# Finer expert-gather batches (two rows instead of four) with a gather lead of two batches, a separately sized diagonal ring and a rescaled interleaving schedule

A Trainium2 kernel in raw Bass, reviewed for correctness before it was run.

## The reference

~~~python
import math
import jax, jax.numpy as jnp
from jax import lax
import numpy as np
D_MODEL = 1024
BATCH = 1
SEQ = 512
DEPTH = 2
CHUNK = 64
RMS_EPS = 1e-6
SSM_GROUP = 16
SSM_WIDTH = D_MODEL // 4
SSM_GROUPS = SSM_WIDTH // SSM_GROUP
SSM_STATE = 64
GMLP_HEADS = 4
GMLP_HEAD_DIM = 64
GMLP_WIDTH = GMLP_HEADS * GMLP_HEAD_DIM
GMLP_BLOCK = 128
ATT_HEADS = 8
ATT_HEAD_DIM = 64
ATT_WIDTH = ATT_HEADS * ATT_HEAD_DIM
KV_RANK = 128
IDX_HEADS = 4
IDX_DIM = 64
TOPK_MAX = 256
Q_BLOCK = 128
MIX_WIDTH = SSM_WIDTH + GMLP_WIDTH + ATT_WIDTH
IN_SIZES = (SSM_WIDTH, GMLP_WIDTH, GMLP_WIDTH, ATT_WIDTH, KV_RANK, IDX_HEADS * IDX_DIM, IDX_DIM, IDX_HEADS)
IN_WIDTH = sum(IN_SIZES)
IN_SPLITS = [sum(IN_SIZES[:i + 1]) for i in range(len(IN_SIZES) - 1)]
PEER_HEADS = 8
PEER_KEY_DIM = 128
PEER_N_KEYS = 128
PEER_N_EXPERTS = PEER_N_KEYS * PEER_N_KEYS
PEER_TOPK = 16
PEER_TOKEN_BLOCK = 128
kernel_name = "hybrid_s5_gmlp_dsa_peer_adaln"
def rms_norm(x, g):
    xf = x.astype(jnp.float32)
    y = xf * lax.rsqrt(jnp.mean(xf * xf, axis=-1, keepdims=True) + RMS_EPS)
    return (y * g.astype(jnp.float32)).astype(x.dtype)
def ssm_mixer(u, a_re_log, a_im, b_re, b_im, c_re, c_im, d_skip, log_dt, w_glu, b_glu):
    f32 = jnp.float32
    Bsz, L, _ = u.shape
    uf = u.astype(f32)
    ug = uf.reshape(Bsz, L, SSM_GROUPS, SSM_GROUP)
    lam_re = -jnp.exp(a_re_log.astype(f32))
    lam_im = a_im.astype(f32)
    dt = jnp.exp(log_dt.astype(f32))[:, None]
    mag = jnp.exp(lam_re * dt)
    abar_re = mag * jnp.cos(lam_im * dt)
    abar_im = mag * jnp.sin(lam_im * dt)
    den = lam_re * lam_re + lam_im * lam_im
    p = abar_re - 1.0
    q = abar_im
    f_re = (p * lam_re + q * lam_im) / den
    f_im = (q * lam_re - p * lam_im) / den
    br = b_re.astype(f32)
    bi = b_im.astype(f32)
    bb_re = f_re[..., None] * br - f_im[..., None] * bi
    bb_im = f_re[..., None] * bi + f_im[..., None] * br
    bu_re = jnp.einsum('gph,blgh->blgp', bb_re, ug)
    bu_im = jnp.einsum('gph,blgh->blgp', bb_im, ug)
    a_re_t = jnp.broadcast_to(abar_re, bu_re.shape)
    a_im_t = jnp.broadcast_to(abar_im, bu_re.shape)
    def combine(left, right):
        a1r, a1i, b1r, b1i = left
        a2r, a2i, b2r, b2i = right
        return (a1r * a2r - a1i * a2i,
                a1r * a2i + a1i * a2r,
                a2r * b1r - a2i * b1i + b2r,
                a2r * b1i + a2i * b1r + b2i)
    _, _, s_re, s_im = lax.associative_scan(combine, (a_re_t, a_im_t, bu_re, bu_im), axis=1)
    y = (jnp.einsum('ghp,blgp->blgh', c_re.astype(f32), s_re)
         - jnp.einsum('ghp,blgp->blgh', c_im.astype(f32), s_im))
    y = y.reshape(Bsz, L, SSM_WIDTH) + d_skip.astype(f32) * uf
    yg = jax.nn.gelu(y)
    out = yg * jax.nn.sigmoid(yg @ w_glu.astype(f32) + b_glu.astype(f32))
    return out.astype(u.dtype)
def gmlp_mixer(u, v, w_sp, b_sp):
    Bsz, L, _ = u.shape
    nb = L // GMLP_BLOCK
    vf = v.reshape(Bsz, nb, GMLP_BLOCK, GMLP_HEADS, GMLP_HEAD_DIM).astype(jnp.float32)
    mu = jnp.mean(vf, axis=-1, keepdims=True)
    var = jnp.mean(jnp.square(vf - mu), axis=-1, keepdims=True)
    vn = ((vf - mu) * lax.rsqrt(var + RMS_EPS)).astype(v.dtype)
    chunk_id = jnp.arange(GMLP_BLOCK) // CHUNK
    mask = chunk_id[:, None] >= chunk_id[None, :]
    w = jnp.where(mask[None], w_sp, 0.0)
    mixed = jnp.einsum('hts,bnshd->bnthd', w, vn) + b_sp.T[None, None, :, :, None]
    out = u.reshape(Bsz, nb, GMLP_BLOCK, GMLP_HEADS, GMLP_HEAD_DIM) * mixed
    return out.reshape(Bsz, L, GMLP_WIDTH)
def dsa_mixer(q, c_kv, q_idx, k_idx, w_idx, w_uk, w_uv):
    f32 = jnp.float32
    Bsz, L = q.shape[0], q.shape[1]
    topk = min(TOPK_MAX, L // 4)
    nqb = L // Q_BLOCK
    slopes = jnp.exp2(-8.0 * (jnp.arange(ATT_HEADS, dtype=f32) + 1.0) / ATT_HEADS)
    q_abs = jnp.einsum('blhd,hdr->blhr', q, w_uk) * (ATT_HEAD_DIM ** -0.5)
    w_scaled = w_idx * (IDX_HEADS ** -0.5)
    key_chunk = jnp.arange(L) // CHUNK
    b_ix = jnp.arange(Bsz)[:, None, None]
    def to_blocks(a):
        return jnp.moveaxis(a.reshape((Bsz, nqb, Q_BLOCK) + a.shape[2:]), 1, 0)
    def block_fn(args):
        qa, qi, wi, qpos = args
        s = jnp.einsum('bthd,bsd->bths', qi, k_idx) * (IDX_DIM ** -0.5)
        score = jnp.einsum('bth,bths->bts', wi, jax.nn.relu(s)).astype(f32)
        adm = key_chunk[None, :] <= (qpos // CHUNK)[:, None]
        score = jnp.where(adm[None], score, -jnp.inf)
        sel_score, sel = lax.top_k(score, topk)
        valid = jnp.isfinite(sel_score)
        kv = c_kv[b_ix, sel]
        logits = jnp.einsum('bthr,btkr->bthk', qa, kv).astype(f32)
        dist = jnp.abs(qpos[None, :, None] - sel).astype(f32)
        logits = logits - slopes[None, None, :, None] * dist[:, :, None, :]
        logits = jnp.where(valid[:, :, None, :], logits, -jnp.inf)
        probs = jax.nn.softmax(logits, axis=-1).astype(kv.dtype)
        return jnp.einsum('bthk,btkr->bthr', probs, kv)
    qpos_blocks = jnp.arange(L).reshape(nqb, Q_BLOCK)
    o = lax.map(block_fn, (to_blocks(q_abs), to_blocks(q_idx), to_blocks(w_scaled), qpos_blocks))
    o = jnp.moveaxis(o, 0, 1).reshape(Bsz, L, ATT_HEADS, KV_RANK)
    out = jnp.einsum('blhr,hrd->blhd', o, w_uv)
    return out.reshape(Bsz, L, ATT_WIDTH)
def peer_ffn(h, w_q, sub_k1, sub_k2, peer_u, peer_v):
    f32 = jnp.float32
    Bsz, L, D = h.shape
    half = PEER_KEY_DIM // 2
    q = (h @ w_q).reshape(Bsz, L, PEER_HEADS, 2, half)
    s1 = jnp.einsum('blhd,nd->blhn', q[..., 0, :], sub_k1).astype(f32)
    s2 = jnp.einsum('blhd,nd->blhn', q[..., 1, :], sub_k2).astype(f32)
    v1, i1 = lax.top_k(s1, PEER_TOPK)
    v2, i2 = lax.top_k(s2, PEER_TOPK)
    ncand = PEER_TOPK * PEER_TOPK
    cand = (v1[..., :, None] + v2[..., None, :]).reshape(Bsz, L, PEER_HEADS, ncand)
    cand_idx = (i1[..., :, None] * PEER_N_KEYS + i2[..., None, :]).reshape(Bsz, L, PEER_HEADS, ncand)
    top_s, pos = lax.top_k(cand, PEER_TOPK)
    experts = jnp.take_along_axis(cand_idx, pos, axis=-1)
    gates = jax.nn.softmax(top_s, axis=-1).astype(h.dtype)
    n_tok = Bsz * L
    nb = n_tok // PEER_TOKEN_BLOCK
    hk = PEER_HEADS * PEER_TOPK
    hb = h.reshape(nb, PEER_TOKEN_BLOCK, D)
    eb = experts.reshape(nb, PEER_TOKEN_BLOCK, hk)
    gb = gates.reshape(nb, PEER_TOKEN_BLOCK, hk)
    def block_fn(args):
        hx, e, g = args
        act = jax.nn.gelu(jnp.einsum('tkd,td->tk', peer_u[e], hx))
        return jnp.einsum('tk,tkd->td', g * act, peer_v[e])
    out = lax.map(block_fn, (hb, eb, gb))
    return out.reshape(Bsz, L, D)
def setup_inputs(seed: int = 0) -> dict:
    key = jax.random.key(seed)
    ks = iter(jax.random.split(key, 40))
    D = D_MODEL
    NL = DEPTH
    def nrm(shape, scale):
        return jax.random.normal(next(ks), shape, jnp.float32) * scale
    x = nrm((BATCH, SEQ, D), 1.0)
    c = nrm((BATCH, D), 1.0)
    norm1_g = 1.0 + nrm((NL, D), 0.02)
    norm2_g = 1.0 + nrm((NL, D), 0.02)
    w_mod = nrm((NL, D, 6 * D), 0.5 * D ** -0.5)
    b_mod = nrm((NL, 6 * D), 0.02)
    w_in = nrm((NL, D, IN_WIDTH), D ** -0.5)
    ssm_a_re_log = math.log(0.5) + nrm((NL, SSM_GROUPS, SSM_STATE), 0.01)
    ssm_a_im = math.pi * jnp.arange(SSM_STATE, dtype=jnp.float32)[None, None, :] + nrm((NL, SSM_GROUPS, SSM_STATE), 0.01)
    ssm_b_re = nrm((NL, SSM_GROUPS, SSM_STATE, SSM_GROUP), (2 * SSM_GROUP) ** -0.5)
    ssm_b_im = nrm((NL, SSM_GROUPS, SSM_STATE, SSM_GROUP), (2 * SSM_GROUP) ** -0.5)
    ssm_c_re = nrm((NL, SSM_GROUPS, SSM_GROUP, SSM_STATE), 2.0 * SSM_STATE ** -0.5)
    ssm_c_im = nrm((NL, SSM_GROUPS, SSM_GROUP, SSM_STATE), 2.0 * SSM_STATE ** -0.5)
    ssm_d = nrm((NL, SSM_WIDTH), 0.5)
    ssm_log_dt = jax.random.uniform(next(ks), (NL, SSM_GROUPS), jnp.float32, math.log(1e-3), math.log(1e-1))
    ssm_w_glu = nrm((NL, SSM_WIDTH, SSM_WIDTH), SSM_WIDTH ** -0.5)
    ssm_b_glu = nrm((NL, SSM_WIDTH), 0.02)
    gmlp_w_sp = nrm((NL, GMLP_HEADS, GMLP_BLOCK, GMLP_BLOCK), 0.05)
    gmlp_b_sp = 1.0 + nrm((NL, GMLP_HEADS, GMLP_BLOCK), 0.02)
    kv_norm_g = 1.0 + nrm((NL, KV_RANK), 0.02)
    w_uk = nrm((NL, ATT_HEADS, ATT_HEAD_DIM, KV_RANK), KV_RANK ** -0.5)
    w_uv = nrm((NL, ATT_HEADS, KV_RANK, ATT_HEAD_DIM), KV_RANK ** -0.5)
    w_out = nrm((NL, MIX_WIDTH, D), MIX_WIDTH ** -0.5)
    peer_w_q = nrm((NL, D, PEER_HEADS * PEER_KEY_DIM), D ** -0.5)
    peer_k1 = nrm((NL, PEER_N_KEYS, PEER_KEY_DIM // 2), (PEER_KEY_DIM // 2) ** -0.5)
    peer_k2 = nrm((NL, PEER_N_KEYS, PEER_KEY_DIM // 2), (PEER_KEY_DIM // 2) ** -0.5)
    peer_u = nrm((NL, PEER_N_EXPERTS, D), D ** -0.5)
    peer_v = nrm((NL, PEER_N_EXPERTS, D), 0.3)
    final_g = 1.0 + nrm((D,), 0.02)
    return {"x": x, "c": c, "norm1_g": norm1_g, "norm2_g": norm2_g, "w_mod": w_mod, "b_mod": b_mod,
            "w_in": w_in, "ssm_a_re_log": ssm_a_re_log, "ssm_a_im": ssm_a_im, "ssm_b_re": ssm_b_re,
            "ssm_b_im": ssm_b_im, "ssm_c_re": ssm_c_re, "ssm_c_im": ssm_c_im, "ssm_d": ssm_d,
            "ssm_log_dt": ssm_log_dt, "ssm_w_glu": ssm_w_glu, "ssm_b_glu": ssm_b_glu,
            "gmlp_w_sp": gmlp_w_sp, "gmlp_b_sp": gmlp_b_sp, "kv_norm_g": kv_norm_g, "w_uk": w_uk,
            "w_uv": w_uv, "w_out": w_out, "peer_w_q": peer_w_q, "peer_k1": peer_k1, "peer_k2": peer_k2,
            "peer_u": peer_u, "peer_v": peer_v, "final_g": final_g}
def reference(x, c, norm1_g, norm2_g, w_mod, b_mod, w_in, ssm_a_re_log, ssm_a_im, ssm_b_re, ssm_b_im,
              ssm_c_re, ssm_c_im, ssm_d, ssm_log_dt, ssm_w_glu, ssm_b_glu, gmlp_w_sp, gmlp_b_sp,
              kv_norm_g, w_uk, w_uv, w_out, peer_w_q, peer_k1, peer_k2, peer_u, peer_v, final_g):
    Bsz, L, _ = x.shape
    c_act = jax.nn.silu(c)
    for l in range(DEPTH):
        mod = c_act @ w_mod[l] + b_mod[l]
        sh1, sc1, g1, sh2, sc2, g2 = jnp.split(mod[:, None, :], 6, axis=-1)
        h = rms_norm(x, norm1_g[l]) * (1.0 + sc1) + sh1
        proj = h @ w_in[l]
        u_a, u_b, v_b, q, ckv, qi, ki, wi = jnp.split(proj, IN_SPLITS, axis=-1)
        y_a = ssm_mixer(u_a, ssm_a_re_log[l], ssm_a_im[l], ssm_b_re[l], ssm_b_im[l], ssm_c_re[l],
                        ssm_c_im[l], ssm_d[l], ssm_log_dt[l], ssm_w_glu[l], ssm_b_glu[l])
        y_b = gmlp_mixer(u_b, v_b, gmlp_w_sp[l], gmlp_b_sp[l])
        y_c = dsa_mixer(q.reshape(Bsz, L, ATT_HEADS, ATT_HEAD_DIM), rms_norm(ckv, kv_norm_g[l]),
                        qi.reshape(Bsz, L, IDX_HEADS, IDX_DIM), ki, wi, w_uk[l], w_uv[l])
        mix = jnp.concatenate([y_a, y_b, y_c], axis=-1)
        x = x + g1 * (mix @ w_out[l])
        h = rms_norm(x, norm2_g[l]) * (1.0 + sc2) + sh2
        x = x + g2 * peer_ffn(h, peer_w_q[l], peer_k1[l], peer_k2[l], peer_u[l], peer_v[l])
    return rms_norm(x, final_g)
_drawn_inputs = setup_inputs
def setup_inputs(seed=0):
    import zlib
    import numpy as np
    out = dict(_drawn_inputs(seed))
    spreads = {}
    factors = {'norm2_g': 4.541,
     'ssm_a_re_log': 64.0,
     'ssm_a_im': 3.188,
     'ssm_b_re': 3.951,
     'ssm_b_im': 4.426,
     'ssm_c_re': 11.869,
     'ssm_c_im': 10.66,
     'ssm_log_dt': 3.597,
     'ssm_w_glu': 5.136,
     'ssm_b_glu': 24.69,
     'gmlp_b_sp': 7.116,
     'kv_norm_g': 7.329,
     'final_g': 19.527}
    for name, (base, spread) in spreads.items():
        noise = np.random.default_rng([zlib.crc32(name.encode()), seed]).standard_normal(out[name].shape)
        drawn = base * np.exp(spread * noise) if base else spread * noise
        out[name] = __import__('jax').numpy.asarray(drawn.astype(out[name].dtype))
    for name, factor in factors.items():
        out[name] = (out[name] * factor).astype(out[name].dtype)
    return out
~~~

## The kernel before

This version passed the check below.

Parts that the change does not touch are left out, as marked.

~~~python
import math
from contextlib import ExitStack
import concourse.bass as bass
from concourse import mybir
F32 = mybir.dt.float32
I32 = mybir.dt.int32
U32 = mybir.dt.uint32
ALU = mybir.AluOpType
ACT = mybir.ActivationFunctionType
AXX = mybir.AxisListType.X
D = 1024
T = 128
SEQ = 512
NB = SEQ // T
DEPTH = 2
KT = D // 128
EPS = 1e-6
IN_W = 1732
AH, AHD, RANK = 8, 64, 128
IH = 4
TOPK = 128
PH, PK, NKEY = 8, 16, 128
HK = PH * PK
NEXP = NKEY * NKEY
NR = 8
GB = 4
NBAT = HK // GB
AHEAD = NR // GB
NEG = -1e30
GONE = -3e38
GELU_A, GELU_S = 0.044715, math.sqrt(2.0 / math.pi)
C_V, C_Q, C_CKV, C_QI, C_KI, C_WI = 512, 768, 1280, 1408, 1664, 1728
GROUPS = [(0, 512), (512, 512), (1024, 512), (1536, IN_W - 1536)]
SHIFT1, SCALE1, GATE1, SHIFT2, SCALE2, GATE2 = range(6)
PACE = {
    "start": [3], "projected": [4, 5, 6, 7], "states": [8], "gated": [9],
    "picked": [10 + (r + 1) * 6 // 16 for r in range(16)],
    "heads": [16 + (3 * h + 1) // 4 for h in range(8)],
    "values": [22], "x1": [23], "h2": [25], "queries": [25],
    "routing": [26, 27, 28, 28, 29, 30],
}
def upto(stage, i=0):
    return PACE[stage][i]
NAMES = """x_in ss1 h_ready hT_ps hT_sb proj_ps proj_sb ki_cached bu_ps bu_used prods y_ps glu_in glu_th
yg_ready z_ps z_th vn_ready ckvn_ready g_ps mix_ready ckvT_ps ckv_cached sc_ps relu_sb qa_ps qa_sb
lg_ps lg_used nmax exp_done p_ready pt_ps pt_sb o_ps o_sb yc_ps yc_sb out_ps x1_ready ss2 h2_ready
h2T_ps h2T_sb pq_ps pq_sb s_ps top_ready gexp routed chain act_pre act_th w_ready diag_ready dots
mixed xn_ready x_stored x1_loaded x1_saved cc_exp crep_ready e_ready e_ps mod_ps mod_added params c_loaded w_l0 w_l1
gain_in state_re debug""".split()
def build(nc, A, out, debug=None):
    ctx = ExitStack()
    with ctx:
        def sb(name, cols, dt=F32, rows=128):
            return ctx.enter_context(nc.sbuf_tensor(name, [rows, cols], dt))
        def ps(name, cols):
            return ctx.enter_context(nc.psum_tensor(name, [128, cols], F32))
        ringU = [sb(f"ringU{i}", D) for i in range(NR)]
        ringV = [sb(f"ringV{i}", D) for i in range(NR)]
        wring = [sb(f"wring{i}", KT * 512) for i in range(2)]
        modb = sb("modb", 6 * D)
        wk = sb("wk", 4 * D)
        xs, hh, hT = sb("xs", D), sb("hh", D), sb("hT", D)
        mixT = sb("mixT", D)
        pr = sb("pr", 3 * 512 + 260)
        h2g, g2g = sb("h2g", D), sb("g2g", D)
        cosT, sinT = sb("cosT", D), sb("sinT", D)
        BBre, BBim = sb("BBre", 256), sb("BBim", 256)
        CCre, nCre, nCim = sb("CCre", 256), sb("nCre", 256), sb("nCim", 256)
        wglu, wuk, wuv, wsT = sb("wglu", 512), sb("wuk", 512), sb("wuv", 512), sb("wsT", 512)
        kT, kvg, bsp = sb("kT", 128), sb("kvg", 128), sb("bsp", 512, rows=1)
        ckv_all, ckvT_all, kiT_all = sb("ckv_all", 512), sb("ckvT_all", 512), sb("kiT_all", 512)
        nd0 = sb("nd0", 512)
        ident = sb("ident", 128)
        diag = sb("diag", GB * 128)
        ones = sb("ones", 64, rows=1)
        gate_w, gate_g = sb("gate_w", HK), sb("gate_g", HK)
        idx_w, idx_g = sb("idx_w", HK, U32), sb("idx_g", HK, U32)
        val, vix = sb("val", 256), sb("vix", 256, U32)
        cv, cpos = sb("cv", HK), sb("cpos", HK, U32)
        m8 = sb("m8", 8)
        sm = pr[:, 0:40 * 8]
        iota16 = sb("iota16", 16)
        cols = sb("cols", 64)
        it = sb("it", 16, I32)
        state = sb("state", 16)
        abat, atmp = sb("abat", 2 * GB), sb("atmp", 2 * GB)
        wbat = sb("wbat", 2 * GB)
        py = ps("py", D)
        pj = [ps("pj0", 512), ps("pj1", 512)]
        pw = ps("pw", 4 * 512)
        x_mid = nc.dram_tensor("x_mid", [SEQ, D], F32, kind="Internal").ap()
        x_mix = nc.dram_tensor("x_mix", [SEQ, D], F32, kind="Internal").ap()
        ux = A["peer_u"].rearrange("l e d -> (l e) d")
        vx = A["peer_v"].rearrange("l e d -> (l e) d")
        def col(i, n=1):
            return cols[:, i:i + n]
        SS1, RS1, SS2, RS2, B128, LIMP, PCOL, HALF, ODD = range(9)
        V5, R5, MU, DEN, NM, RD, WSC, DSK, BGH, CACT, EVEN = 9, 14, 19, 23, 31, 39, 47, 51, 53, 55, 63
        S = {n: ctx.enter_context(nc.semaphore(n)) for n in NAMES}
        nums = sorted(s.num for s in S.values())
        assert nums == list(range(nums[0], nums[0] + len(nums)))
        arrive = ctx.enter_context(nc.semaphore("arrive"))
        go = {e: ctx.enter_context(nc.semaphore("go_" + e)) for e in ("pool", "act", "pe", "dve")}
        landU = [ctx.enter_context(nc.semaphore(f"landU{i}")) for i in range(NR)]
        landV = [ctx.enter_context(nc.semaphore(f"landV{i}")) for i in range(NR)]
        consts = ctx.enter_context(nc.semaphore("consts"))
        LAND = 16 * HK // NR
        NPAR = 35
# ... lines 109 to 128 left out
        @block.gpsimd
        def _(pool):
            pool.memset(ident[:, :], 0.0).then_inc(consts, 1)
            pool.memset(ones[:, :], 1.0).then_inc(consts, 1)
            pool.memset(ckv_all[:, :], 0.0).then_inc(consts, 1)
            pool.memset(ckvT_all[:, :], 0.0).then_inc(consts, 1)
            pool.memset(kiT_all[:, :], 0.0).then_inc(consts, 1)
            pool.iota(wk[:, 0:512].bitcast(I32), pattern=[[1, 512]], base=0, channel_multiplier=-1).then_inc(consts, 1)
            pool.iota(it[:, 0:1], pattern=[[0, 1]], base=0, channel_multiplier=1).then_inc(consts, 1)
            pool.iota(wk[:, 512:528].bitcast(I32), pattern=[[1, 16]], base=0, channel_multiplier=0).then_inc(consts, 1)
            pool.wait_ge(consts, 8)
            pool.affine_select(out=ident[:, :], in_=ident[:, :], compare_op=ALU.not_equal, fill=1.0,
                               base=0, pattern=[[-1, 128]], channel_multiplier=1).then_inc(consts, 1)
            def leg(l, b, mixers, g, before):
                def rows(ring, land, src, j, freed, idx):
                    for k in range(j * GB, (j + 1) * GB):
                        if k >= NR and g is not None:
                            pool.wait_ge(freed, k - NR + 1)
                        pool.indirect_dma_start(
                            out=ring[k % NR][:, :], out_offset=None, in_=src,
                            in_offset=bass.IndirectOffsetOnAxis(ap=idx[:, k % HK:k % HK + 1], axis=0),
                        ).then_inc(land[k % NR], 16)
                if g is not None:
                    rows(ringU, landU, ux, AHEAD, S["dots"], idx_g)
                    for j in range(AHEAD, NBAT):
                        if j + 1 < NBAT:
                            rows(ringU, landU, ux, j + 1, S["dots"], idx_g)
                        rows(ringV, landV, vx, j, S["mixed"], idx_g)
                if mixers:
                    pool.wait_ge(S["routed"], 1)
                    for j in range(NBAT, NBAT + AHEAD):
                        rows(ringU, landU, ux, j, S["dots"], idx_w)
                    for j in range(NBAT, NBAT + AHEAD):
                        rows(ringV, landV, vx, j, S["mixed"], idx_w)
                meet(pool, "pool")
            legs(pool, leg)
        @block.scalar
        def _(a):
            def leg(l, b, mixers, g, before):
                done = [0]
                def gathered(n):
                    if g is None:
                        return
                    while done[0] < n:
                        j = done[0]
                        if j < NBAT:
                            a.wait_ge(S["act_pre"], j + 1)
                            a.activation(atmp[:, (j % 2) * GB:(j % 2 + 1) * GB], atmp[:, (j % 2) * GB:(j % 2 + 1) * GB],
                                         ACT.Tanh, scale=GELU_S).then_inc(S["act_th"], 1)
                        if j >= 1:
                            a.wait_ge(S["w_ready"], j)
                            for k in range((j - 1) * GB, j * GB):
                                if k >= GB:
                                    a.wait_ge(S["mixed"], k - GB + 1)
                                a.activation(diag[:, (k % GB) * 128:(k % GB + 1) * 128], ident[:, :], ACT.Copy,
                                             scale=wbat[:, k % (2 * GB):k % (2 * GB) + 1]).then_inc(S["diag_ready"], 1)
                        done[0] += 1
                def copy(dst, src, sem):
                    a.activation(dst, src, ACT.Copy).then_inc(S[sem], 1)
                if mixers:
                    if is_first(b):
                        a.wait_ge(S["c_loaded"], 16)
                        a.activation(cols[:, EVEN - 8:EVEN], sm[:, 312:320], ACT.Exp, scale=-1.0).then_inc(S["cc_exp"], 1)
                    a.wait_ge(S["x_in"], 16)
                    if is_first(b):
                        gathered(2)
                        a.wait_ge(S["mod_added"], 24)
                    a.activation(hh[:, :], xs[:, :], ACT.Square, accum_out=col(SS1)).then_inc(S["ss1"], 1)
                    gathered(upto("start"))
                    for n in range(2):
                        a.wait_ge(S["hT_ps"], n + 1)
                        copy(hT[:, n * 512:(n + 1) * 512], pj[n][:, :], "hT_sb")
                    for n in range(4):
                        a.wait_ge(S["proj_ps"], n + 1)
                        wide = 512 if n < 3 else 260
                        copy(pr[:, n * 512:n * 512 + wide], pj[n % 2][:, 0:wide], "proj_sb")
                        if n < 3:
                            gathered(upto("projected", n))
                    copy(kiT_all[:, bass.ds(b * T, T)], pj[1][:, 128:256], "ki_cached")
                    gathered(upto("states"))
                    a.wait_ge(S["ckvT_ps"], 1)
                    copy(ckvT_all[:, bass.ds(b * T, T)], pj[1][:, 256:384], "ckv_cached")
                    copy(ckv_all[:, bass.ds(b * T, T)], wk[:, 1664:1792], "ckv_cached")
                    a.wait_ge(S["glu_in"], 1)
                    a.activation(wk[:, 256:512], wk[:, 256:512], ACT.Tanh, scale=GELU_S).then_inc(S["glu_th"], 1)
                    gathered(upto("gated"))
                    a.wait_ge(S["z_ps"], 1)
                    for j in range(2):
# ... lines 217 to 222 left out
                    for n in range(2):
                        a.wait_ge(S["qa_ps"], n + 1)
                        a.activation(hh[:, n * 512:(n + 1) * 512], pj[n][:, :], ACT.Copy,
                                     scale=AHD ** -0.5).then_inc(S["qa_sb"], 1)
                    gathered(upto("picked", 15))
                    def evac_p(h):
                        a.wait_ge(S["pt_ps"], h + 1)
# ... lines 230 to 237 left out
                    for h in range(AH):
# ... lines 239 to 243 left out
                        if h >= 1:
                            evac_p(h - 1)
                        gathered(upto("heads", h))
                    evac_p(AH - 1)
                    a.wait_ge(S["yc_ps"], 1)
                    copy(mixT[:, 512:1024], pw[:, 1536:2048], "yc_sb")
                    gathered(upto("values"))
                    a.wait_ge(S["x1_ready"], 2)
                    gathered(upto("x1"))
                    a.activation(wk[:, 1024:2048], xs[:, :], ACT.Square, accum_out=col(SS2)).then_inc(S["ss2"], 1)
                    gathered(upto("h2"))
                    for n in range(2):
                        a.wait_ge(S["h2T_ps"], n + 1)
                        copy(hT[:, n * 512:(n + 1) * 512], pj[n][:, :], "h2T_sb")
                    for n in range(2):
                        a.wait_ge(S["pq_ps"], n + 1)
                        copy(pr[:, n * 512:(n + 1) * 512], pj[n][:, :], "pq_sb")
                        if n == 0:
                            gathered(upto("queries"))
                    gathered(upto("routing", 4))
                    a.wait_ge(S["top_ready"], 1)
                    a.activation(gate_w[:, :], gate_w[:, :], ACT.Exp).then_inc(S["gexp"], 1)
                gathered(NBAT + 1)
                meet(a, "act")
            legs(a, leg)
        @block.tensor
        def _(t):
            t.wait_ge(consts, 9)
            def leg(l, b, mixers, g, before):
                done = [0]
                def gathered(n):
                    if g is None:
                        return
                    while done[0] < n:
                        j = done[0]
                        if j >= 1:
                            for k in range((j - 1) * GB, j * GB):
                                t.wait_ge(S["diag_ready"], k + 1)
                                t.wait_ge(landV[k % NR], before + 16 * (k // NR + 1))
                                for c in range(2):
                                    mm = t.matmul(py[:, c * 512:(c + 1) * 512], diag[:, (k % GB) * 128:(k % GB + 1) * 128],
                                                  ringV[k % NR][:, c * 512:(c + 1) * 512], start=k == 0, stop=k == HK - 1)
                                mm.then_inc(S["mixed"], 1)
                        done[0] += 1
                def turn(dst, src, last=None):
                    m = t.transpose(dst, src, ident[:, :])
                    if last:
                        m.then_inc(S[last], 1)
                wn = [0]
                def weights():
                    n = wn[0]
                    wn[0] += 1
                    t.wait_ge(S[f"w_l{n % 2}"], 16 * (n // 2 + 1))
                    return wring[n % 2]
                if mixers:
                    if is_first(b):
                        t.wait_ge(S["e_ready"], 1)
                        for i in range(2):
                            turn(pw[:, i * 128:(i + 1) * 128], wk[:, 512 + i * 128:640 + i * 128])
                            turn(pw[:, 256 + i * 128:384 + i * 128], wk[:, 768 + i * 128:896 + i * 128])
                            turn(pw[:, 512 + i * 128:640 + i * 128], wk[:, 1280 + i * 128:1408 + i * 128])
                            turn(pw[:, 768 + i * 128:896 + i * 128], wk[:, 1536 + i * 128:1664 + i * 128])
                        for h in range(4):
                            turn(pw[:, 1024 + h * 128:1152 + h * 128], wk[:, 2048 + h * 128:2176 + h * 128])
                        turn(pw[:, 1536:1664], wk[:, 1792:1920], "e_ps")
                        t.wait_ge(S["crep_ready"], 1)
                        for n in range(12):
                            wt = weights()
                            if n >= 2:
                                t.wait_ge(S["mod_added"], n - 1)
                            for k in range(KT):
                                mm = t.matmul(pj[n % 2][:, :], mixT[:, k * 128:(k + 1) * 128], wt[:, k * 512:(k + 1) * 512],
                                              start=k == 0, stop=k == KT - 1)
                            mm.then_inc(S["mod_ps"], 1)
                            gathered(n // 4)
                    gathered(2)
                    t.wait_ge(S["h_ready"], 1)
                    for k in range(KT):
                        turn(pj[k // 4][:, (k % 4) * 128:(k % 4 + 1) * 128], hh[:, k * 128:(k + 1) * 128],
                             "hT_ps" if k % 4 == 3 else None)
                    t.wait_ge(S["hT_sb"], 2)
                    def across(dst, wt, gc, c0, width, last=None):
                        for k in range(KT):
                            mm = t.matmul(dst, wt[:, k * gc + c0:k * gc + c0 + width], hT[:, k * 128:(k + 1) * 128],
                                          start=k == 0, stop=k == KT - 1)
                        return mm
                    def along(dst, wt, gc, c0, width):
                        for k in range(KT):
                            mm = t.matmul(dst, hT[:, k * 128:(k + 1) * 128], wt[:, k * gc + c0:k * gc + c0 + width],
                                          start=k == 0, stop=k == KT - 1)
                        return mm
                    wt = weights()
                    for f in range(4):
                        mm = across(pj[0][:, f * 128:(f + 1) * 128], wt, 512, f * 128, 128)
                    mm.then_inc(S["proj_ps"], 1)
                    gathered(upto("projected", 0) - 1)
                    wt = weights()
                    along(pj[1][:, 0:256], wt, 512, 0, 256)
                    for f in range(2):
# ... lines 343 to 351 left out
                    mm.then_inc(S["bu_ps"], 1)
                    gathered(upto("projected", 1) - 1)
                    wt = weights()
                    for f in range(2):
                        across(pj[0][:, f * 128:(f + 1) * 128], wt, 512, f * 128, 128)
                    along(pj[0][:, 256:384], wt, 512, 256, 128)
                    across(pj[0][:, 384:512], wt, 512, 384, 128).then_inc(S["proj_ps"], 1)
                    gathered(upto("projected", 2) - 1)
                    wt = weights()
                    gc = GROUPS[3][1]
# ... lines 362 to 365 left out
                    along(pj[1][:, 256:260], wt, gc, 192, 4).then_inc(S["proj_ps"], 1)
                    gathered(upto("projected", 3) - 1)
                    t.wait_ge(S["prods"], 1)
                    t.wait_ge(S["proj_sb"], 3)
# ... lines 370 to 376 left out
                    mm.then_inc(S["y_ps"], 1)
                    gathered(upto("states") - 1)
                    t.wait_ge(S["vn_ready"], 1)
                    t.wait_ge(S["ki_cached"], 1)
# ... lines 381 to 387 left out
                    turn(pj[1][:, 256:384], wk[:, 1664:1792], "ckvT_ps")
                    gathered(upto("gated") - 1)
                    t.wait_ge(S["yg_ready"], 1)
                    for jo in range(2):
# ... lines 392 to 404 left out
                    for n in range(2):
# ... lines 406 to 409 left out
                        mm.then_inc(S["qa_ps"], 1)
                    gathered(upto("picked", 15) - 1)
                    t.wait_ge(S["relu_sb"], 4)
                    t.wait_ge(S["qa_sb"], 2)
                    def logits(h):
# ... lines 415 to 417 left out
                        t.matmul(pw[:, (h % 2) * 512:(h % 2 + 1) * 512], q, ckvT_all[:, :],
                                 start=True, stop=True).then_inc(S["lg_ps"], 1)
                    def values(h):
                        t.wait_ge(S["p_ready"], h + 1)
                        if h >= 2:
# ... lines 423 to 433 left out
                    for h in range(AH):
                        logits(h)
                        if h >= 1:
                            values(h - 1)
                        gathered(upto("heads", h) - 1)
                    values(AH - 1)
                    t.wait_ge(S["o_sb"], 2)
                    for h in range(AH):
                        mm = t.matmul(pw[64 * (h % 2):64 * (h % 2) + 64, 1536 + (h // 2) * 128:1664 + (h // 2) * 128],
                                      wuv[:, h * 64:(h + 1) * 64], pr[:, h * 128:(h + 1) * 128], start=True, stop=True)
                    mm.then_inc(S["yc_ps"], 1)
                    gathered(upto("values") - 1)
                    t.wait_ge(S["yc_sb"], 1)
                    for n in range(2):
# ... lines 448 to 451 left out
                        mm.then_inc(S["out_ps"], 1)
                    gathered(upto("h2") - 1)
                    t.wait_ge(S["h2_ready"], 1)
                    for k in range(KT):
# ... lines 456 to 458 left out
                    for n in range(2):
# ... lines 460 to 463 left out
                        if n == 0:
                            gathered(upto("queries") - 1)
                    t.wait_ge(S["pq_sb"], 2)
                    for half in range(2):
# ... lines 468 to 470 left out
                    mm.then_inc(S["s_ps"], 1)
                    gathered(upto("routing", 4) - 1)
                gathered(NBAT + 1)
                meet(t, "pe")
            legs(t, leg)
        @block.vector
        def _(v):
# ... lines 478 to 488 left out
            def leg(l, b, mixers, g, before):
# ... lines 490 to 499 left out
                def weigh(j):
                    v.wait_ge(S["act_th"], j + 1)
                    s = slice((j % 2) * GB, (j % 2 + 1) * GB)
                    link(v.scalar_tensor_tensor(wbat[:, s], atmp[:, s], 1.0, abat[:, s], ALU.add, ALU.mult))
                    v.tensor_tensor(wbat[:, s], wbat[:, s], gate_g[:, j * GB:(j + 1) * GB], ALU.mult).then_inc(S["w_ready"], 1)
                def gathered(n):
                    if g is None:
                        return
                    while done[0] < n:
                        j = done[0]
                        if j < NBAT:
                            s = slice((j % 2) * GB, (j % 2 + 1) * GB)
                            for k in range(j * GB, (j + 1) * GB):
                                v.wait_ge(landU[k % NR], before + 16 * (k // NR + 1))
                                c = k % (2 * GB)
                                v.tensor_tensor_reduce(out=ringU[k % NR][:, :], in0=ringU[k % NR][:, :], in1=h2g[:, :],
                                                       scale=1.0, scalar=0.0, op0=ALU.mult, op1=ALU.add,
                                                       accum_out=abat[:, c:c + 1]).then_inc(S["dots"], 1)
                            v.wait_ge(S["dots"], (j + 1) * GB)
                            link(v.tensor_tensor(atmp[:, s], abat[:, s], abat[:, s], ALU.mult))
                            link(v.tensor_scalar(atmp[:, s], atmp[:, s], GELU_A, 1.0, ALU.mult, ALU.add))
                            v.tensor_tensor(atmp[:, s], atmp[:, s], abat[:, s], ALU.mult).then_inc(S["act_pre"], 1)
                        if j >= 1:
                            if j >= 3:
                                v.wait_ge(S["diag_ready"], (j - 2) * GB)
                            weigh(j - 1)
                        done[0] += 1
# ... lines 527 to 553 left out
                def parameters():
# ... lines 555 to 656 left out
                            note(v.tensor_copy(e5[lo:lo + 64, :, :, gg, :], s5[lo:lo + 64]))
                    for at, to in ((1024, 1280), (1152, 1536)):
                        for gg, msk in ((0, EVEN), (1, ODD)):
                            c4 = wk[:, to:to + 256].rearrange("p (j g n) -> p j g n", j=2, g=2)[:, :, gg, :]
                            s4 = wk[:, at:at + 128].rearrange("p (j n) -> p j n", j=2)
                            note(v.tensor_scalar(c4, s4, col(msk), None, ALU.mult))
                    settled()
                    v.tensor_copy(m8[:, :], mag).then_inc(S["e_ready"], 1)
                    v.wait_ge(S["e_ps"], 1)
                    note(v.tensor_copy(BBre[:, :], pw[:, 0:256]))
                    note(v.tensor_copy(BBim[:, :], pw[:, 256:512]))
                    note(v.tensor_copy(CCre[:, :], pw[:, 512:768]))
                    note(v.tensor_scalar(nCre[:, :], pw[:, 512:768], -1.0, None, ALU.mult))
                    note(v.tensor_scalar(nCim[:, :], pw[:, 768:1024], -1.0, None, ALU.mult))
                    note(v.tensor_copy(wsT[:, :], pw[:, 1024:1536]))
                    note(v.tensor_copy(kT[:, :], pw[:, 1536:1664]))
                    settled()
                    link(v.memset(wsT[64:128, :].rearrange("p (h t) -> p h t", h=4)[:, :, 0:64], 0.0))
                    link(v.tensor_scalar(cols[:, BGH:BGH + 2], cols[:, BGH:BGH + 2], 0.5, None, ALU.mult))
                    link(v.memset(state[:, :], 0.0))
                    link(v.memset(col(B128), 0.0))
                    link(v.tensor_scalar(col(LIMP), col(HALF), 64.0, 64.0, ALU.mult, ALU.add))
                    link(v.tensor_tensor(col(LIMP), col(LIMP), col(PCOL), ALU.subtract))
                    gathered(1)
                    for n in range(12):
                        v.wait_ge(S["mod_ps"], n + 1)
                        v.tensor_tensor(modb[:, n * 512:(n + 1) * 512], modb[:, n * 512:(n + 1) * 512], pj[n % 2][:, :],
                                        ALU.add).then_inc(S["mod_added"], 1)
                        gathered(n // 4)
                    v.wait_ge(S["mod_added"], 12)
                    for i, gain in ((SCALE1, hh), (SCALE2, hT)):
                        m = modb[:, i * D:(i + 1) * D]
                        v.scalar_tensor_tensor(m, m, 1.0, gain[:, :], ALU.add, ALU.mult).then_inc(S["mod_added"], 6)
                    v.wait_ge(S["mod_added"], 24)
                def mod(i, c0=0, n=D):
                    return modb[:, i * D + c0:i * D + c0 + n]
                def normed(ss, rs, scale, shift, ready):
                    link(v.tensor_scalar(col(ss), col(ss), 1.0 / D, EPS, ALU.mult, ALU.add))
                    rsqrt(col(rs), col(ss), it[:, 2:3])
                    link(v.scalar_tensor_tensor(hh[:, :], xs[:, :], col(rs), mod(scale), ALU.mult, ALU.mult))
                    v.tensor_tensor(hh[:, :], hh[:, :], mod(shift), ALU.add).then_inc(S[ready], 1)
                def mixer():
                    if is_first(b):
                        parameters()
                    else:
                        link(v.tensor_scalar(col(B128), col(B128), 128.0, None, ALU.add))
                        link(v.tensor_scalar(col(LIMP), col(LIMP), 128.0, None, ALU.add))
                    gathered(1)
                    v.wait_ge(S["ss1"], 1)
                    normed(SS1, RS1, SCALE1, SHIFT1, "h_ready")
                    gathered(upto("projected", 1))
                    v.wait_ge(S["bu_ps"], 1)
                    pq = pw[:, :].rearrange("p (q r x) -> p q r x", q=4, r=2)
                    bre, bim = pq[:, :, 0, :], pq[:, :, 1, :]
                    def q4(x):
                        return x.rearrange("p (q x) -> p q x", q=4)
                    t1, t2, t3, t4 = (wk[:, i * D:(i + 1) * D] for i in range(4))
                    cosq, sinq = q4(cosT[:, :]), q4(sinT[:, :])
                    note(v.tensor_tensor(q4(t1), bre, cosq, ALU.mult))
                    note(v.tensor_tensor(q4(t2), bim, sinq, ALU.mult))
                    note(v.tensor_tensor(q4(t3), bim, cosq, ALU.mult))
                    settled()
                    v.tensor_tensor(q4(t4), bre, sinq, ALU.mult).then_inc(S["bu_used"], 1)
                    note(v.tensor_tensor(t1, t1, t2, ALU.add))
                    v.wait_ge(S["bu_used"], 1)
                    link(v.tensor_tensor(t3, t3, t4, ALU.subtract))
                    gathered(upto("projected", 2))
                    for m in range(8):
                        ms = slice(m * 128, (m + 1) * 128)
                        mg = m8[:, m:m + 1].broadcast_to([128, 128])
                        note(v.tensor_tensor_scan(t2[:, ms], mg, t1[:, ms], state[:, m:m + 1], ALU.mult, ALU.add))
                        note(v.tensor_tensor_scan(t4[:, ms], mg, t3[:, ms], state[:, 8 + m:9 + m], ALU.mult, ALU.add))
                    settled()
                    gathered(upto("projected", 3))
                    note(v.tensor_tensor(t1, t2, cosT[:, :], ALU.mult))
                    note(v.tensor_tensor(t3, t4, sinT[:, :], ALU.mult))
# ... lines 733 to 758 left out
                    v.scalar_tensor_tensor(wk[:, 1664:1792], ckv, col(R5 + 4), kvg[:, :], ALU.mult, ALU.mult).then_inc(S["ckvn_ready"], 1)
                    gathered(upto("states"))
                    v.wait_ge(S["g_ps"], 1)
                    v.tensor_tensor(mixT[:, 256:512], pj[1][:, 0:256], pr[:, 256:512], ALU.mult).then_inc(S["mix_ready"], 1)
# ... lines 763 to 772 left out
                    v.tensor_scalar(y, y, 0.5, None, ALU.mult).then_inc(S["yg_ready"], 1)
                    gathered(upto("gated"))
                    v.wait_ge(S["z_th"], 2)
                    link(v.scalar_tensor_tensor(yt, wk[:, 512:768], 1.0, y, ALU.add, ALU.mult))
# ... lines 777 to 790 left out
                    link(v.tensor_tensor(nd, am, nd, ALU.add))
                    gathered(upto("gated") + 1)
                    for r in range(TOPK // 8):
                        link(v.max(val[:, 0:8], sc))
                        link(v.match_replace(sc, val[:, 0:8], sc, GONE))
                        gathered(upto("picked", r))
                    link(v.tensor_scalar(D_, sc, -2e38, NEG, ALU.is_gt, ALU.mult))
                    link(v.tensor_tensor(D_, D_, nd, ALU.add))
                    def scale_p(h):
                        v.wait_ge(S["exp_done"], h + 1)
                        link(v.reciprocal(col(RD + h), col(DEN + h)))
                        P = wk[:, 3072 + (h % 2) * 512:3584 + (h % 2) * 512]
                        v.tensor_scalar(P, P, col(RD + h), None, ALU.mult).then_inc(S["p_ready"], 1)
                    for h in range(AH):
# ... lines 805 to 807 left out
                        L = wk[:, 2048 + (h % 2) * 512:2560 + (h % 2) * 512]
# ... lines 809 to 812 left out
                        if h >= 1:
                            scale_p(h - 1)
                        gathered(upto("heads", h))
                    scale_p(AH - 1)
                    gathered(upto("values"))
                    for n in range(2):
                        v.wait_ge(S["out_ps"], n + 1)
# ... lines 820 to 822 left out
                    v.wait_ge(S["x1_ready"], 2)
                    gathered(upto("x1"))
                    v.wait_ge(S["ss2"], 1)
                    normed(SS2, RS2, SCALE2, SHIFT2, "h2_ready")
                    gathered(upto("h2"))
                    v.wait_ge(S["s_ps"], 1)
                    s16 = pw[:, :].rearrange("p (f n) -> p f n", f=16)
# ... lines 830 to 835 left out
                    for f in range(16):
                        note(v.max_index(i16[:, f, 0:8], v16[:, f, 0:8], s16[:, f, :]))
                        note(v.match_replace(r16[:, f, :], v16[:, f, 0:8], s16[:, f, :], GONE))
                        if f % 8 == 7:
                            gathered(upto("routing", f // 8))
                    settled()
                    for f in range(16):
# ... lines 843 to 846 left out
                    settled()
                    gathered(upto("routing", 2))
                    cand = wk[:, 0:2048].rearrange("p (h a b) -> p h a b", h=8, a=16)
                    va = val[:, 0:128].unsqueeze(2).broadcast_to([128, 128, 16]).rearrange("p (h a) b -> p h a b", h=8)
# ... lines 851 to 864 left out
                    settled()
                    gathered(upto("routing", 3))
                    for h in range(PH):
                        note(v.max(cv8[:, h, 8:16], d8[:, h, :]))
# ... lines 869 to 871 left out
                    settled()
                    gathered(upto("routing", 4))
                    gw8 = gate_w[:, :].rearrange("p (h k) -> p h k", h=8)
                    v.tensor_tensor(gw8, cv8, cv8[:, :, 0:1].broadcast_to([128, 8, 16]), ALU.subtract).then_inc(S["top_ready"], 1)
# ... lines 876 to 888 left out
                    for src, half, dst in ((af, 0, e1), (bf, 1, e2)):
# ... lines 890 to 893 left out
                        link(v.tensor_reduce(dst, eq, AXX, ALU.add))
                        gathered(upto("routing", 5))
                    link(v.tensor_scalar(e1, e1, float(NKEY), float(l * NEXP), ALU.mult, ALU.add))
                    link(v.tensor_tensor(e1, e1, e2, ALU.add))
# ... lines 898 to 904 left out
                if mixers:
                    mixer()
                gathered(NBAT + 1)
                if g is not None:
                    v.wait_ge(S["mixed"], HK)
                    v.wait_ge(S["x1_loaded"], 16)
                    link(v.tensor_tensor(wk[:, 0:D], py[:, :], g2g[:, :], ALU.mult))
                    if g[0] < DEPTH - 1:
                        v.tensor_tensor(wk[:, D:2 * D], wk[:, 0:D], wk[:, 3 * D:4 * D], ALU.add).then_inc(S["xn_ready"], 1)
# ... lines 914 to 923 left out
                if mixers:
                    note(v.tensor_copy(h2g[:, :], hh[:, :]))
                    note(v.tensor_copy(g2g[:, :], mod(GATE2)))
                    note(v.tensor_copy(gate_g[:, :], gate_w[:, :]))
                    note(v.tensor_copy(idx_g[:, :], idx_w[:, :]))
                meet(v, "dve")
            legs(v, leg)
        @block.sync
        def _(sp):
# ... lines 933 to 935 left out
            def leg(l, b, mixers, g, before):
# ... lines 937 to 1020 left out
                sp.sem_clear(range(nums[0], nums[-1] + 1))
                for s in go.values():
                    sp.sem_inc(s, 1)
            legs(sp, leg)
_INS = ["x", "c", "norm1_g", "norm2_g", "w_mod", "b_mod", "w_in", "ssm_a_re_log", "ssm_a_im", "ssm_b_re",
# ... lines 1026 to 1028 left out
DEBUG = None
def kernel(**inputs):
# ... lines 1031 to 1035 left out
    for name in _INS:
        a = np.ascontiguousarray(inputs[name])
        arrays[f"in_{name}"] = a
        A[name] = nc.dram_tensor(f"in_{name}", a.shape, mybir.dt.from_np(a.dtype), kind="ExternalInput").ap()
    out = nc.dram_tensor("out", (1, SEQ, D), F32, kind="ExternalOutput").ap()
# ... lines 1041 to 1044 left out
~~~

## The change

The change halves the batch of PEER expert rows from four to two, so that dots, GELU weighting and diagonal matmuls are interleaved more finely with the next block's mixer work. U rows are now gathered `LEAD = 2` batches ahead of V rows, and the diagonal buffer keeps four slots through its own constant `ND`. The `PACE` table and the pacing calls in the parameter section are rescaled to 64 batches, so the gather work spreads evenly over each leg.

~~~diff
--- before.py
+++ after.py
@@ -22,23 +22,25 @@
 PH, PK, NKEY = 8, 16, 128
 HK = PH * PK
 NEXP = NKEY * NKEY
 NR = 8
-GB = 4
+GB = 2
 NBAT = HK // GB
 AHEAD = NR // GB
+LEAD = 2
+ND = 4
 NEG = -1e30
 GONE = -3e38
 GELU_A, GELU_S = 0.044715, math.sqrt(2.0 / math.pi)
 C_V, C_Q, C_CKV, C_QI, C_KI, C_WI = 512, 768, 1280, 1408, 1664, 1728
 GROUPS = [(0, 512), (512, 512), (1024, 512), (1536, IN_W - 1536)]
 SHIFT1, SCALE1, GATE1, SHIFT2, SCALE2, GATE2 = range(6)
 PACE = {
-    "start": [3], "projected": [4, 5, 6, 7], "states": [8], "gated": [9],
-    "picked": [10 + (r + 1) * 6 // 16 for r in range(16)],
-    "heads": [16 + (3 * h + 1) // 4 for h in range(8)],
-    "values": [22], "x1": [23], "h2": [25], "queries": [25],
-    "routing": [26, 27, 28, 28, 29, 30],
+    "start": [6], "projected": [8, 10, 12, 14], "states": [16], "gated": [18],
+    "picked": [20 + (r + 1) * 3 // 4 for r in range(16)],
+    "heads": [32 + (h + 1) * 3 // 2 for h in range(8)],
+    "values": [45], "x1": [47], "h2": [50], "queries": [50],
+    "routing": [52, 54, 56, 57, 59, 61],
 }
 def upto(stage, i=0):
     return PACE[stage][i]
 NAMES = """x_in ss1 h_ready hT_ps hT_sb proj_ps proj_sb ki_cached bu_ps bu_used prods y_ps glu_in glu_th
@@ -70,9 +72,9 @@
         kT, kvg, bsp = sb("kT", 128), sb("kvg", 128), sb("bsp", 512, rows=1)
         ckv_all, ckvT_all, kiT_all = sb("ckv_all", 512), sb("ckvT_all", 512), sb("kiT_all", 512)
         nd0 = sb("nd0", 512)
         ident = sb("ident", 128)
-        diag = sb("diag", GB * 128)
+        diag = sb("diag", ND * 128)
         ones = sb("ones", 64, rows=1)
         gate_w, gate_g = sb("gate_w", HK), sb("gate_g", HK)
         idx_w, idx_g = sb("idx_w", HK, U32), sb("idx_g", HK, U32)
         val, vix = sb("val", 256), sb("vix", 256, U32)
@@ -148,12 +150,13 @@
                             out=ring[k % NR][:, :], out_offset=None, in_=src,
                             in_offset=bass.IndirectOffsetOnAxis(ap=idx[:, k % HK:k % HK + 1], axis=0),
                         ).then_inc(land[k % NR], 16)
                 if g is not None:
-                    rows(ringU, landU, ux, AHEAD, S["dots"], idx_g)
+                    for j in range(AHEAD, AHEAD + LEAD):
+                        rows(ringU, landU, ux, j, S["dots"], idx_g)
                     for j in range(AHEAD, NBAT):
-                        if j + 1 < NBAT:
-                            rows(ringU, landU, ux, j + 1, S["dots"], idx_g)
+                        if j + LEAD < NBAT:
+                            rows(ringU, landU, ux, j + LEAD, S["dots"], idx_g)
                         rows(ringV, landV, vx, j, S["mixed"], idx_g)
                 if mixers:
                     pool.wait_ge(S["routed"], 1)
                     for j in range(NBAT, NBAT + AHEAD):
@@ -177,11 +180,11 @@
                                          ACT.Tanh, scale=GELU_S).then_inc(S["act_th"], 1)
                         if j >= 1:
                             a.wait_ge(S["w_ready"], j)
                             for k in range((j - 1) * GB, j * GB):
-                                if k >= GB:
-                                    a.wait_ge(S["mixed"], k - GB + 1)
-                                a.activation(diag[:, (k % GB) * 128:(k % GB + 1) * 128], ident[:, :], ACT.Copy,
+                                if k >= ND:
+                                    a.wait_ge(S["mixed"], k - ND + 1)
+                                a.activation(diag[:, (k % ND) * 128:(k % ND + 1) * 128], ident[:, :], ACT.Copy,
                                              scale=wbat[:, k % (2 * GB):k % (2 * GB) + 1]).then_inc(S["diag_ready"], 1)
                         done[0] += 1
                 def copy(dst, src, sem):
                     a.activation(dst, src, ACT.Copy).then_inc(S[sem], 1)
@@ -280,9 +283,9 @@
                             for k in range((j - 1) * GB, j * GB):
                                 t.wait_ge(S["diag_ready"], k + 1)
                                 t.wait_ge(landV[k % NR], before + 16 * (k // NR + 1))
                                 for c in range(2):
-                                    mm = t.matmul(py[:, c * 512:(c + 1) * 512], diag[:, (k % GB) * 128:(k % GB + 1) * 128],
+                                    mm = t.matmul(py[:, c * 512:(c + 1) * 512], diag[:, (k % ND) * 128:(k % ND + 1) * 128],
                                                   ringV[k % NR][:, c * 512:(c + 1) * 512], start=k == 0, stop=k == HK - 1)
                                 mm.then_inc(S["mixed"], 1)
                         done[0] += 1
                 def turn(dst, src, last=None):
@@ -314,10 +317,10 @@
                             for k in range(KT):
                                 mm = t.matmul(pj[n % 2][:, :], mixT[:, k * 128:(k + 1) * 128], wt[:, k * 512:(k + 1) * 512],
                                               start=k == 0, stop=k == KT - 1)
                             mm.then_inc(S["mod_ps"], 1)
-                            gathered(n // 4)
-                    gathered(2)
+                            gathered(n // 2)
+                    gathered(1)
                     t.wait_ge(S["h_ready"], 1)
                     for k in range(KT):
                         turn(pj[k // 4][:, (k % 4) * 128:(k % 4 + 1) * 128], hh[:, k * 128:(k + 1) * 128],
                              "hT_ps" if k % 4 == 3 else None)
@@ -676,14 +679,14 @@
                     link(v.memset(state[:, :], 0.0))
                     link(v.memset(col(B128), 0.0))
                     link(v.tensor_scalar(col(LIMP), col(HALF), 64.0, 64.0, ALU.mult, ALU.add))
                     link(v.tensor_tensor(col(LIMP), col(LIMP), col(PCOL), ALU.subtract))
-                    gathered(1)
+                    gathered(0)
                     for n in range(12):
                         v.wait_ge(S["mod_ps"], n + 1)
                         v.tensor_tensor(modb[:, n * 512:(n + 1) * 512], modb[:, n * 512:(n + 1) * 512], pj[n % 2][:, :],
                                         ALU.add).then_inc(S["mod_added"], 1)
-                        gathered(n // 4)
+                        gathered(n // 2)
                     v.wait_ge(S["mod_added"], 12)
                     for i, gain in ((SCALE1, hh), (SCALE2, hT)):
                         m = modb[:, i * D:(i + 1) * D]
                         v.scalar_tensor_tensor(m, m, 1.0, gain[:, :], ALU.add, ALU.mult).then_inc(S["mod_added"], 6)
@@ -700,9 +703,9 @@
                         parameters()
                     else:
                         link(v.tensor_scalar(col(B128), col(B128), 128.0, None, ALU.add))
                         link(v.tensor_scalar(col(LIMP), col(LIMP), 128.0, None, ALU.add))
-                    gathered(1)
+                    gathered(2)
                     v.wait_ge(S["ss1"], 1)
                     normed(SS1, RS1, SCALE1, SHIFT1, "h_ready")
                     gathered(upto("projected", 1))
                     v.wait_ge(S["bu_ps"], 1)
~~~

## The check

The check is the build for the chip, then a run in the instruction-level simulator with its race detector on. The run must end, and the outputs must be finite and agree with the reference within bounds. The ways it can end:

A. it passes
B. a data race: two accesses to the same memory (SBUF, PSUM or DRAM) that nothing orders, a PSUM bank conflict among them
C. a semaphore race: a wait that different increments can meet, or an increment or clear that is not ordered with a wait and can change what the wait sees
D. deadlock or hang: instructions wait on each other for ever, whether the build finds the cycle, the simulator stops, or the run times out
E. NaN or inf turns up in an output or on the way
F. wrong values: finite, but they differ from the reference by more than the check allows
G. a read of memory that was never written or still holds another tile's data, or an access out of bounds
H. the build refuses the kernel: no space, an operand or instruction that the hardware rules do not allow, or a check of the builder such as low-precision accumulation
I. the chip stops the program with an error

## The review, before the run

**Constants.** `GB = 2` gives `NBAT = 64` and `AHEAD = 4`. `NR = 8`, `ND = 4` and `HK = 128` are the old sizes.

**Gather rings: safe.** Pool issues U batches 4 and 5, then U(j+2) and V(j) for j = 4..63, so every k from 8 to 127 is issued once per ring. Row k waits for `dots` or `mixed` ≥ k−7, which frees its slot. The prefetch is still k = 128..135. Landing counts, `before + 16 * (k // NR + 1)`, do not depend on `GB`.

**abat, atmp, wbat (now four columns): safe.** `weigh(j-1)` overwrites the slot of batch j−3 after `diag_ready` ≥ (j−2)·2, which covers that batch. The atmp slot of batch j was last used by batch j−2, whose tanh the vector engine awaited one step earlier.

**diag: no overwrite.** The scalar engine waits `mixed` ≥ k−`ND`+1 before reusing slot k % 4, and the matmul reads the same slot.

**py and numerics: safe.** The start and stop flags still fall on k = 0 and k = 127, and the order of the sum is unchanged.

**Pool order: not a cycle by itself.** U(j) follows V(j−3), which needs `mixed` ≥ 2j−12. That is several batches behind the vector engine.

**Pacing between engines: the place that deserves least trust.** A `gathered(n)` call runs steps 0..n−1. Step j on the scalar engine does tanh for batch j and diagonals for batch j−1. Step j on the tensor engine mixes batch j−1, so `gathered(1)` there does no matmul.

Take a leg with mixers and a previous block to gather, where b is not the first block:

- Scalar: it issues the square for `ss1`, then `gathered(upto("start"))` with `"start": [6]`, so steps 0..5. Only afterwards does it wait for `hT_ps` and copy `hT`, incrementing `hT_sb`.
- Vector: `gathered(2)`, then `h_ready`, then `gathered(10)`. It supplies `act_pre` and `w_ready` through step 3 without trouble.
- Tensor: `gathered(1)`, wait for `h_ready`, the transposes, then `t.wait_ge(S["hT_sb"], 2)`. `mixed` is still 0, because `sem_clear` zeroed it at the end of the previous leg.

Scalar step 1 writes diagonals k = 0, 1 and step 2 writes k = 2, 3, both without a wait on `mixed`. Step 3 writes k = 4, and `a.wait_ge(S["mixed"], k - ND + 1)` asks for `mixed` ≥ 1. The first increment of `mixed` comes from tensor step 1, inside `gathered(upto("projected", 0) - 1)`. That call lies after the `hT_sb` wait and the first projection. The scalar engine waits for the tensor engine, which waits for the scalar engine's copies of `hT`.

The old numbers closed this. Scalar `gathered(3)` reached k = 7 and needed `mixed` ≥ 4, and tensor `gathered(2)` had already mixed k = 0..3. The new code doubles the scalar target but lowers the tensor target. With `start` = 6 the scalar engine reaches k = 9 and needs `mixed` ≥ 6, so the tensor engine would have to call `gathered(4)` before `h_ready`.

**First block of the second layer.** The scalar engine still calls `gathered(2)` before `a.wait_ge(S["mod_added"], 24)`, so it has written only diagonals 0 and 1. The tensor loop now calls `gathered(n // 2)`. At n = 6 that is step 2, which waits `diag_ready` ≥ 3, while `mod_added` cannot reach 24 until all twelve `mod_ps` groups are done. This is a second cycle. The vector engine's `gathered(n // 2)` would block there too, at step 3 on `act_th` ≥ 3. Under `n // 4` the tensor engine stopped at step 1, which needs only batch 0.

The very first leg has nothing to gather and should finish. The next mixer leg then blocks. No race, bounds or build problem was found ahead of that point.

A 2%, B 1%, C 1%, D 94%, E 0%, F 1%, G 0%, H 1%, I 0%

Forecast: D

## The result

The version deadlocked.

~~~text
DeadlockException: Deadlock detected!
simulate(): machine quiescent with 8 timeline(s) still parked — deadlock:
  core 0 I-11669: parked on SemWait { wait: SyncWait { sync_type: semaphore, id: 154, ant_name: Some("diag_ready"), wait_mode: sem_ge_imm, wait_value: Some(6), wait_reg: None }, receive_overhead_ns: 11 }
  core 0 I-147: parked on SemWait { wait: SyncWait { sync_type: semaphore, id: 156, ant_name: Some("mixed"), wait_mode: sem_ge_imm, wait_value: Some(1), wait_reg: None }, receive_overhead_ns: 8 }
  core 0 I-17631: parked on SemWait { wait: SyncWait { sync_type: semaphore, id: 105, ant_name: Some("proj_ps"), wait_mode: sem_ge_imm, wait_value: Some(1), wait_reg: None }, receive_overhead_ns: 0 }
  core 0 I-4306: parked on SemWait { wait: SyncWait { sync_type: semaphore, id: 156, ant_name: Some("mixed"), wait_mode: sem_ge_imm, wait_value: Some(1), wait_reg: None }, receive_overhead_ns: 8 }
  core 0 I-4308: parked on DeviceAcquire { device: Engine { engine: Activation, component: WAIT_STAGE }, role: OTHER, parts: DeviceParts { mask: 65535, mode: 0 } }
  core 0 I-4310: parked on DeviceAcquire { device: Engine { engine: Activation, component: WAIT_STAGE }, role: OTHER, parts: DeviceParts { mask: 65535, mode: 0 } }
  core 0 I-4312: parked on DeviceAcquire { device: Engine { engine: Activation, component: WAIT_STAGE }, role: OTHER, parts: DeviceParts { mask: 65535, mode: 0 } }
  core 0 I-6999: parked on SemWait { wait: SyncWait { sync_type: semaphore, id: 104, ant_name: Some("hT_sb"), wait_mode: sem_ge_imm, wait_value: Some(2), wait_reg: None }, receive_overhead_ns: 12 }
  Core 0: PE waits for ACT, ACT waits for PE.
  The program has branches, so an instruction said to be still to come may never run.
  Core 0: PE is stuck at I-6999 (EventSemaphore, just before kernel.py:330): hT_sb (Sem104) is 0 and must be >= 2. ACT I-4324 (Activation, kernel.py:190) would add 1, but comes 10 instructions after I-4306, where ACT is stuck; 5 more instructions would add to it.
  Core 0: ACT is stuck at I-4306 (Activation, kernel.py:186): mixed (Sem156) is 0 and must be >= 1. PE I-7041 (Matmult, kernel.py:287) would add 1, but comes 35 instructions after I-6999, where PE is stuck; 511 more instructions would add to it.
  Core 0: PL is stuck at I-147 (RegisterMove, just before kernel.py:149): mixed (Sem156) is 0 and must be >= 1. PE I-7041 (Matmult, kernel.py:287) would add 1, but comes 35 instructions after I-6999, where PE is stuck; 511 more instructions would add to it.
[cut]
~~~

## The repair

A later version passed the same check. Against the failing version:

~~~diff
--- before.py
+++ after.py
@@ -29,19 +29,19 @@
 LEAD = 2
 ND = 4
 NEG = -1e30
 GONE = -3e38
 GELU_A, GELU_S = 0.044715, math.sqrt(2.0 / math.pi)
 C_V, C_Q, C_CKV, C_QI, C_KI, C_WI = 512, 768, 1280, 1408, 1664, 1728
 GROUPS = [(0, 512), (512, 512), (1024, 512), (1536, IN_W - 1536)]
 SHIFT1, SCALE1, GATE1, SHIFT2, SCALE2, GATE2 = range(6)
 PACE = {
-    "start": [6], "projected": [8, 10, 12, 14], "states": [16], "gated": [18],
+    "start": [3], "projected": [8, 10, 12, 14], "states": [16], "gated": [18],
     "picked": [20 + (r + 1) * 3 // 4 for r in range(16)],
     "heads": [32 + (h + 1) * 3 // 2 for h in range(8)],
     "values": [45], "x1": [47], "h2": [50], "queries": [50],
     "routing": [52, 54, 56, 57, 59, 61],
 }
 def upto(stage, i=0):
     return PACE[stage][i]
 NAMES = """x_in ss1 h_ready hT_ps hT_sb proj_ps proj_sb ki_cached bu_ps bu_used prods y_ps glu_in glu_th
 yg_ready z_ps z_th vn_ready ckvn_ready g_ps mix_ready ckvT_ps ckv_cached sc_ps relu_sb qa_ps qa_sb
@@ -188,19 +188,19 @@
                         done[0] += 1
                 def copy(dst, src, sem):
                     a.activation(dst, src, ACT.Copy).then_inc(S[sem], 1)
                 if mixers:
                     if is_first(b):
                         a.wait_ge(S["c_loaded"], 16)
                         a.activation(cols[:, EVEN - 8:EVEN], sm[:, 312:320], ACT.Exp, scale=-1.0).then_inc(S["cc_exp"], 1)
                     a.wait_ge(S["x_in"], 16)
                     if is_first(b):
-                        gathered(2)
+                        gathered(5)
                         a.wait_ge(S["mod_added"], 24)
                     a.activation(hh[:, :], xs[:, :], ACT.Square, accum_out=col(SS1)).then_inc(S["ss1"], 1)
                     gathered(upto("start"))
                     for n in range(2):
                         a.wait_ge(S["hT_ps"], n + 1)
                         copy(hT[:, n * 512:(n + 1) * 512], pj[n][:, :], "hT_sb")
                     for n in range(4):
                         a.wait_ge(S["proj_ps"], n + 1)
                         wide = 512 if n < 3 else 260
~~~

## Which parts matter

Each of these was run through the same check:

- only the part of the repair at lines 38 to 38 (from `"start": [6], "projected": [8, 10, 12, 14], "states": [16], "gated": [`) of the failing version: deadlocked, as before
- only the part of the repair at lines 197 to 197 (from `gathered(2)`) of the failing version: deadlocked, as before

## Why

**The lines.** Three lines make the cycle that the tool reports: `"start": [6]`, the tensor engine's `gathered(1)` before `h_ready`, and the scalar engine's wait for a free diagonal, `a.wait_ge(S["mixed"], k - ND + 1)`.

**Code order in a leg with mixers, a block to gather, and `b` not first.**

- Scalar: the square for `ss1`, then `gathered(6)` (steps 0 to 5), then the two copies that add to `hT_sb`.
- Tensor: `gathered(1)`, which is step 0 and does no matmul; `h_ready`; the transposes; `t.wait_ge(S["hT_sb"], 2)`; the first projection. Only then comes `gathered(upto("projected", 0) - 1)`, whose step 1 first adds to `mixed`.

**The arithmetic.** With `GB = 2` the scalar engine writes diagonals 0 and 1 in step 1, and 2 and 3 in step 2. Neither step waits on `mixed`. Step 3 reaches k = 4 and needs `mixed` ≥ 4 − 4 + 1 = 1. The holder is tensor step 1, which lies after the `hT_sb` wait. `hT_sb` comes from scalar copies that lie after step 3. The tool prints exactly this: ACT at `mixed` ≥ 1, PE at `hT_sb` ≥ 2, both semaphores at 0.

**The other waiters follow from it.**

- `diag_ready` stands at 4. The wait for 6 is vector step 5, (5 − 2) · 2, inside `gathered(10)` after `h_ready`. That places the hang in a leg whose block is not first.
- The Pool engine's `mixed` ≥ 1 is the wait before V row 8.
- `proj_ps` ≥ 1 needs the projection behind the `hT_sb` wait. The printed part does not name its engine.

**First repair line.** `"start": [3]` stops the scalar engine after diagonal 3, before any wait on `mixed`. It then copies `hT`, the tensor engine projects and mixes, and the later scalar steps find their slots freed.

**Second repair line.** This cures another cycle, in a leg with `is_first(b)` and a block to gather. There `gathered(2)` writes only diagonals 0 and 1 before `a.wait_ge(S["mod_added"], 24)`. The tensor engine's `gathered(n // 2)` reaches step 2 at n = 6 and needs `diag_ready` ≥ 3. It stops with seven groups added to `mod_ps`. The vector engine then waits for the eighth, so `mod_added` never reaches 24.

With `gathered(5)` the scalar engine writes diagonals up to 7. That is exactly what the tensor loop consumes, since 11 // 2 = 5. The highest wait, `mixed` ≥ 4, is met by tensor step 2 at n = 6.

**What the runs settle.** Each line alone deadlocked and both together passed, so both are needed. They cure the faults rather than silence the check: waits keep their meaning and only the place of the work moves. `LEAD`, `ND`, the Pool loop, the diagonal indexing and the other `PACE` entries stand unchanged in the passing version. The ring of four did not shrink, but the failing schedule asked the scalar engine to outrun it.

**Not settled.** The single-line runs are reported only as deadlocked, so where each stopped is read from the code. The lines that define `legs` and `is_first` are left out, so the number of the failing leg is not known.

## On a chip

The fault would hang a chip as well: the waits are in the program itself, and the Trainium skill's "Trainium Architecture — The Big Picture" says that engines run their own instruction streams and meet only through semaphores. The skill's "Debugging Trainium Hangs" lists unsatisfiable semaphore waits as a cause of hangs, which end in an execution timeout. No chip run is shown.

## The review in hindsight

The forecast was right, and so was the cycle. The deciding step counted what each `gathered(n)` performs on each engine: scalar step 3 "asks for `mixed` ≥ 1", while the first increment lies after the tensor engine's `hT_sb` wait. Checking that the old pair, `gathered(3)` against `gathered(2)`, balanced showed which numbers had come apart.

The second cycle, in the first block of a later layer, was also found before any run. The repair and the two single-line runs bear it out.

One detail there is wrong: "The vector engine's `gathered(n // 2)` would block there too, at step 3 on `act_th` ≥ 3." Vector step 3 belongs to n = 8. At n = 6 the vector engine runs step 2, whose `weigh(1)` needs only `act_th` ≥ 2, and two tanh steps have been done. It passes, and then stops at n = 7 on `mod_ps` ≥ 8, because the tensor engine never issues that group. Reading `v.wait_ge(S["mod_ps"], n + 1)` ahead of the `gathered` call would have shown it. The cycle holds all the same.

## What to carry to other kernels

When a batch size changes under a hand-written interleaving, recompute for every engine how many ring slots each pacing call consumes and how many the partner has filled or freed by that point in its own code order. A producer must not be paced past the ring's depth ahead of a step that the consumer needs in order to free a slot. Do this separately for each kind of leg: here the ordinary block and the first block had different cycles, and repairing either alone still deadlocked.
